# A change to a kernel

A Trainium2 kernel in raw Bass. Each change is traced through the code before it is run; then its result is given, and at the end why.

## The inputs

From the reference program:

~~~python
D_MODEL = 1024
BATCH = 1
SEQ = 256
DEPTH = 2
CTX_LEN = 256
GRID_W = 64
CHUNK = 64
CONV_W = 5
EPS = 1e-6
SSD_HEAD_DIM = 64
SSD_INNER = D_MODEL
SSD_HEADS = SSD_INNER // SSD_HEAD_DIM
SSD_GROUPS = 2
SSD_STATE = 128
SSD_CONV_DIM = SSD_INNER + 2 * SSD_GROUPS * SSD_STATE
GLA_HEADS = 4
GLA_KEY = D_MODEL // 2
GLA_VAL = D_MODEL
GLA_DK = GLA_KEY // GLA_HEADS
GLA_DV = GLA_VAL // GLA_HEADS
GLA_GATE_RANK = 16
GLA_GATE_NORM = 16.0
GDN_DK = 128
GDN_DV = 128
GDN_QK_HEADS = D_MODEL // GDN_DK
GDN_V_HEADS = 2 * GDN_QK_HEADS
GDN_KEY = GDN_QK_HEADS * GDN_DK
GDN_VAL = GDN_V_HEADS * GDN_DV
GDN_CONV_DIM = 2 * GDN_KEY + GDN_VAL
D_FF = ((8 * D_MODEL + 3 * 256 - 1) // (3 * 256)) * 256
EV_SPLITS = (SSD_INNER, SSD_CONV_DIM, SSD_HEADS, SSD_HEADS,
             GLA_KEY, GLA_KEY, GLA_VAL, GLA_VAL, GLA_GATE_RANK, GLA_GATE_RANK)
EV_IN = sum(EV_SPLITS)
EV_OUT = SSD_INNER + GLA_VAL
OD_IN = sum(OD_SPLITS)
OD_OUT = GDN_VAL
~~~

The reference program's inputs, by name, type and shape:

~~~text
x: float32 [1, 256, 1024]
c: float32 [1, 1024]
ctx: float32 [1, 256, 1024]
c_ctx: float32 [1024]
mod_w: float32 [2, 1024, 6144]
mod_b: float32 [2, 6144]
norm_mix: float32 [2, 1024]
norm_ffn: float32 [2, 1024]
ffn_w1: float32 [2, 1024, 2816]
ffn_w3: float32 [2, 1024, 2816]
ffn_w2: float32 [2, 2816, 1024]
ev_w_in: float32 [1, 1024, 5696]
ssd_conv_w: float32 [1, 5, 1536]
ssd_conv_b: float32 [1, 1536]
ssd_dt_bias: float32 [1, 2, 16]
ssd_a_log: float32 [1, 2, 16]
ssd_d: float32 [1, 16]
ssd_norm: float32 [1, 1024]
gla_gate_w: float32 [1, 2, 16, 512]
gla_gate_b: float32 [1, 2, 512]
gla_norm: float32 [1, 256]
ev_w_out: float32 [1, 2048, 1024]
od_w_in: float32 [1, 1024, 6208]
gdn_conv_w: float32 [1, 5, 4096]
gdn_dt_bias: float32 [1, 2, 16]
gdn_a_log: float32 [1, 2, 16]
gdn_norm: float32 [1, 128]
od_w_out: float32 [1, 2048, 1024]
final_norm: float32 [1024]
~~~

## The kernel

This version passes the check below. Parts that the changes do not touch are left out, as marked.

~~~python
from contextlib import ExitStack
import numpy as np
import concourse.bass as bass
from concourse import mybir
P = 128
F32 = mybir.dt.float32
ALU = mybir.AluOpType
ACT = mybir.ActivationFunctionType
AX_X = mybir.AxisListType.X
D = 1024
KC = D // P
CTX = 256
LAT = 256
T = CTX + LAT
TT = T // P
# ... lines 16 to 54 left out
NROW = 144
# ... lines 56 to 94 left out
def gdn_masks():
# ... lines 96 to 102 left out
    for ty in range(2):
        for h in range(2):
            d = h ^ ty
            rows = slice(64 * h, 64 * h + 64)
# ... lines 107 to 181 left out
def pack_weights(w):
# ... lines 183 to 188 left out
    def wide(mat, c0, n, kcs=(KC,)):
# ... lines 190 to 251 left out
def backbone(nc, x_in, w_in, cols_in, rows_in, gate_in, const_in, out):
    plan = make_plan()
    ctx = ExitStack()
    with ctx:
# ... lines 256 to 265 left out
        rows = sb("rows", [1, NROW])
        mod = sb("mod", [P, 2, 48, 2])
        gain = sb("gain", [P, 2, 2, KC, 2])
        wide = sb("wide", [P, 3, T])
        small = sb("small", [P, 1024])
        gl_tmp = sb("gl_tmp", [P, T])
# ... lines 272 to 274 left out
        ws = sb("ws", [P, 9216])
        arena = sb("arena", [P, 20480])
        extra = sb("extra", [P, 3072])
        psum = ctx.enter_context(nc.psum_tensor("psum", [P, 8, 512], F32))
# ... lines 279 to 284 left out
        def area(where, start, *dims):
            n = int(np.prod(dims))
            a = where[:, start:start + n]
            assert start + n <= where.shape[1], (start, dims)
            names = "abcd"[:len(dims)]
            if len(dims) == 1:
                return a
            kw = {names[i]: dims[i] for i in range(len(dims) - 1)}
            return a.rearrange(f"p ({' '.join(names)}) -> p {' '.join(names)}", **kw)
# ... lines 294 to 360 left out
        b_lane = area(small, 896, 4, 32)
        g_state = area(ws, 0, 2, V_H, P)
        g_inv = (area(ws, 4096, 32, 64), area(ws, 6144, 32, 64))
        g_r = (area(ws, 8192, 4, P), area(extra, 2560, 4, P))
        g_vn = area(ws, 8704, 4, P)
# ... lines 366 to 371 left out
        homes = ((ws[:, 0:2048], ws[:, 2048:4096], ws[:, 6144:8192]),
                 (extra[:, 0:2048], ws[:, 2048:4096], ws[:, 0:2048]),
                 (ring[:, 0, :], ring[:, 1, :], ring[:, 2, :]),
                 (extra[:, 0:2048], ring[:, 1, :], ring[:, 2, :]))
        def u_flat(b):
            return homes[b][0]
# ... lines 378 to 388 stand in the diff
            return rs_k[:, i * T:(i + 1) * T] if i < 8 else rs_q[:, (i - 8) * LAT:(i - 7) * LAT]
        def l2_src(i):
            return k1[:, i] if i < 8 else q1[:, i - 8]
# ... lines 392 to 397 stand in the diff
            return d, k, h, TILE_AT[d][k]
        def tiles_done(p):
# ... lines 400 to 408 left out
        def product_bank(n):
            return (item_banks(n)[1], n % 4 // 2 * 256) if n < 8 else (item_banks(n)[1], 0)
# ... lines 411 to 417 stand in the diff
            if i < 8:
                return 2 + i // 4, i % 4
# ... lines 420 to 430 left out
        MOD1_COPIED = {MOD1_SLOTS[m]: MOD1_EARLY + m // 2 for m in range(1, len(MOD1_SLOTS), 2)}
        MOD1_TAKEN = {i + 1: q for i, q in MOD1_COPIED.items()}
        assert len(MOD1_TAKEN) == len(MOD1_SLOTS) // 2
        OFF_FIRST = {12: 2, 20: 3}
        OFF_SECOND = {13: 2, 21: 3}
        OFF_TAKEN = {0: 1, 14: 2, 22: 3}
        def chunk(c):
            s, cc = c // 4, c % 4
            ty, ab = cc // 2, (0, 1, 1, 0)[cc]
            return ty, ab, 2 * s + ab, ty * 4 + 2 * s + ab
        def batch(b):
# ... lines 442 to 474 left out
        S = {n: sem(n) for n in """
            ab_ln ab_raw beta c_ready decay dt_ln dt_raw edge edge_sums eps_set final_ready gk
            gk_ln gk_raw gl_ready gla_att gla_exp gla_far gla_kdec gla_lv gla_masked gla_near gla_out
            gla_qk gla_scores gla_taken gla_zeroed h_ready hidden k_copied k_tok k_tok1 k_tr k_tr1 l2_ln l2_mul l2_rs
            l2_sq l2_sum merged mix_rs mix_transposed mixed banks_zeroed mod_columns mod_copied mod_rows mod_taken mod1_used rows_copied rows_spread rs scaled
            square square_used ssd_bc ssd_diag ssd_dt ssd_exp ssd_masked ssd_p ssd_pair ssd_r ssd_seg ssd_summed ssd_x ssd_y
            dt_copied dt_turned late_rows late_copied late_columns late_taken summed neg_eg beta_lanes inv_zeroed z_done z_taken z_ready
            """.split()}
        conv_sems = {stage: {n: sem(f"{n}_{stage}") for n in "conv padded silu tr tr_taken".split()}
                     for stage in ("xbc", "qkv")}
        s_masks = sem("gdn_masks_loaded")
# ... lines 486 to 492 stand in the diff
        def drained(eng, b):
            eng.wait_ge(s_drained[b % 4], b // 4 + 1)
        def in_order(eng, steps):
            counts = {}
            def own(ins, s):
                counts[id(s)] = counts.get(id(s), 0) + 1
                eng.wait_ge(s, counts[id(s)])
            def link(ins):
                own(ins.then_inc(steps, 1), steps)
# ... lines 502 to 516 left out
        def seg(s):
# ... lines 518 to 525 left out
        def _(sp):
# ... lines 527 to 529 left out
            sp.dma_start(rows[:, :], rows_in).then_inc(s_in, 16)
            sp.dma_start(const[:, 0:6, :], consts[:, 0:6, :]).then_inc(s_in, 16)
            sp.dma_start(const[:, NCONST - 1:NCONST, :], consts[:, NCONST - 1:NCONST, :]).then_inc(s_in, 16)
            for n, (ncol, kc, release) in enumerate(plan.blocks):
# ... lines 534 to 540 left out
                if n == out1:
# ... lines 542 to 548 left out
                    sp.wait_ge(G["inv"], 4)
# ... lines 550 to 552 left out
                if n >= FIRST + RING:
# ... lines 554 to 556 left out
                    else:
                        sp.wait_ge({"done": s_done, "used": s_used, "rows": S["late_rows"], "z": S["z_done"]}[kind], value)
# ... lines 559 to 563 left out
        def _(pe):
# ... lines 565 to 711 left out
                if q > 0:
                    pe.wait_ge(S["mod_taken"], q)
                mod_products(plan.stages["mod1"][q][0], 7).then_inc(S["mod_rows"], 1)
            def mod1_half(m):
                q, half = MOD1_EARLY + m // 2, m % 2
                if m == 0:
                    pe.wait_ge(G["inv"], 2)
                if half == 0:
                    pe.wait_ge(S["mod_copied"], q)
                pe.wait_ge(s_mod1[m % 2], 16 * (m // 2 + 1))
                w = mod1_home[:, m % 2, :].rearrange("p (c n) -> p c n", c=KC // 2)
                for c in range(KC // 2):
                    last = mm(psum[32 * c:32 * c + 2, BQ, :], csilu[:, half * KC // 2 + c, :], w[:, c, :],
# ... lines 725 to 736 left out
            def norm_sum(tag, c):
                lo = NORMS[tag][2] * CTX
                pe.wait_ge(S["square"], NORM_AT[tag][0] * KC + c + 1)
                mm(psum[:, 5, lo:T], ones, wide[:, c % 2, lo:T], start=(c == 0), stop=(c == KC - 1)).then_inc(S["square_used"], 1)
            def gemm_and_norm(stage, src, total, tag, meanwhile=None):
                for g in range(D // CB):
                    gemm(stage, g, src, total, lo=NORMS[tag][2] * CTX, meanwhile=meanwhile if g == 0 else None)
# ... lines 744 to 750 left out
            def conv_stage(stage):
                C = conv_sems[stage]
                info = CONVS[stage]
                for g in range(info["tiles"] // 2):
                    src = lambda c, s=span(stage, 2 * g): hT[:, c, s]
# ... lines 756 to 771 left out
            def transpose_conv(stage, t):
# ... lines 773 to 777 left out
                src = dest if dest is not None else conv_out[:, n % 2]
# ... lines 779 to 1024 left out
            def l2_sums(p):
                for i in (2 * p, 2 * p + 1):
# ... lines 1027 to 1029 left out
                    mm(psum[:, 4 + i % 2, l2_span(i)], ones, wide[:, i % 2, l2_span(i)]).then_inc(S["l2_sum"], 1)
            def key_rows(h):
                if h < 2:
                    pe.wait_ge(G["mul"], 8)
# ... lines 1034 to 1045 left out
            def gdn():
                def item(b, nl):
# ... lines 1048 to 1051 left out
                    dec = wide[:, n % 2, :].rearrange("p (u y) -> p u y", y=64)
                    if n == 0:
                        pe.wait_ge(S["l2_ln"], 16)
                        pe.wait_ge(S["l2_mul"], 8)
                        pe.wait_ge(conv_sems["qkv"]["tr_taken"], 16)
                    elif n == 20:
                        pe.wait_ge(G["inv"], 3)
                    if n > 8:
                        pe.wait_ge(G["exp"], n)
                    elif 2 <= n < 8:
                        pe.wait_ge(G["exp"], n - 1)
                    pe.wait_ge(G["dec"], n + 1)
# ... lines 1064 to 1071 left out
                    last.then_inc(G["seg"], 1)
# ... lines 1073 to 1075 left out
                    if n > 8:
                        pe.wait_ge(G["mul"], n)
                    elif n >= 2:
                        pe.wait_ge(G["mul"], n - 1)
# ... lines 1080 to 1091 left out
                                last = mm(psum[halves(h), PB, 64 * q:64 * q + 64], k1[:, hq, at:at + 64], q1[:, hq, at - CTX:at - CTX + 64])
                    last.then_inc(G["kk"], 1)
                def off_diagonal_first(b, halves_of=(0, 1)):
# ... lines 1095 to 1107 stand in the diff
                    base_r = bases(b)[0]
                    for hf in halves_of:
                        pe.wait_ge(G["z_copied"], 2 * b + hf + 1)
                        for u in range(16):
# ... lines 1112 to 1118 stand in the diff
                                else:
                                    last = mm(psum[rows, half_bank(b, hf), cols_], ru, zu)
                        last.then_inc(G["off"], 1)
                def solve(i):
                    c, g = i // 4, i % 4
                    ty, ab, j, e = chunk(c)
                    if g == 0 and c % 2 == 0:
                        pe.wait_ge(G["inv"], c // 2 + 1)
# ... lines 1127 to 1134 left out
                    for v in range(4):
                        for h in range(2):
                            rows = halves(h)
                            o, y = psum[rows, BX, v * P:(v + 1) * P], g_inv[ty][rows, 16 * ab + 4 * g + v, :]
# ... lines 1139 to 1158 left out
                def query_reads(i):
                    c, g = i // 4, i % 4
                    ty, ab, j, e = chunk(c)
                    if i == 16:
                        pe.wait_ge(S["l2_mul"], 16)
# ... lines 1164 to 1186 left out
                def outputs(i):
# ... lines 1188 to 1190 left out
                    pe.wait_ge(G["mask"], 4 if c < 6 else 8)
# ... lines 1192 to 1195 left out
                    for v in range(4):
                        for h in range(2):
                            rows = halves(h)
                            last = mm(psum[rows, BO, v * P:(v + 1) * P], att_unit(c // 2, 16 * ab + 4 * g + v)[rows], g_vn[rows, v, :])
# ... lines 1200 to 1211 left out
                        off_diagonal_first(0)
                off_diagonal_second(0)
                pe.wait_ge(S["k_tok1"], QK_H)
# ... lines 1215 to 1223 stand in the diff
                        reads(i + 1)
                    elif SUMMED < i < 30:
# ... lines 1226 to 1230 left out
                    if i in OFF_SECOND:
                        off_diagonal_second(OFF_SECOND[i], (0,))
                    if i in MOD1_TAKEN:
                        mod1_columns(MOD1_TAKEN[i])
                    for m in range(len(MOD1_SLOTS)):
                        if MOD1_SLOTS[m] == i:
# ... lines 1237 to 1242 stand in the diff
                        off_diagonal_second(OFF_SECOND[i], (1,))
                    if 15 <= i < 31:
# ... lines 1245 to 1249 left out
            mm(psum[:, 7, 0:NROW], ones[0:1, :], rows[0:1, :]).then_inc(S["rows_spread"], 1)
# ... lines 1251 to 1292 left out
        def _(act):
            link, own = in_order(act, steps["act"])
            def f(o, i, func, **kw):
                return nc.scalar.activation(o, i, func, **kw)
            def load_tables(n):
                nc.scalar.add_instruction(mybir.InstLoadActFuncSet(name=nc.get_next_instruction_name(), ins=[], outs=[], act_func_set_id=n))
            def mod_copy(q):
                b = out_of("mod0", q)
                act.wait_ge(s_done, b + 1)
                f(mod_row[:, q * 512:(q + 1) * 512], psum[:, b % 4, :], ACT.Copy).then_inc(s_drained[b % 4], 1)
                act.wait_ge(s_drained[b % 4], b // 4 + 1)
            def late_copy(q):
# ... lines 1305 to 1307 left out
                own(f(late_row, psum[:, 4, :], ACT.Copy).then_inc(S["late_copied"], 1), S["late_copied"])
            def mod1_copy(q, bank):
# ... lines 1310 to 1312 left out
                own(f(mod_piece, psum[:, bank, :], ACT.Copy).then_inc(S["mod_copied"], 1), S["mod_copied"])
            def norm(tag):
# ... lines 1315 to 1321 left out
                for c in range(KC):
# ... lines 1323 to 1326 left out
                    own(f(wide[:, c % 2, lo:T], xT[:, c, lo:T], ACT.Square).then_inc(S["square"], 1), S["square"])
# ... lines 1328 to 1331 left out
                own(f(wide[:, 2, lo:T], wide[:, 2, lo:T], ACT.Exp, scale=-0.5).then_inc(S["rs"], 1), S["rs"])
# ... lines 1333 to 1341 left out
            def conv_stage(stage):
# ... lines 1343 to 1360 left out
                for t in range(n_tiles):
# ... lines 1362 to 1368 left out
                    f(raw[:, t % 2, s0:s1, PAD:PAD + CTX], psum[:, b % 4, s0 * CTX:T].rearrange("p (s t) -> p s t", t=CTX), ACT.Copy).then_inc(s_drained[b % 4], 1)
# ... lines 1370 to 1389 left out
            def z_copy(fill):
                act.wait_ge(S["z_done"], fill + 1)
                g, f_ = fill // 2, fill % 2
                own(f(z0[:, 2 * f_:2 * f_ + 2, g * CB:(g + 1) * CB], psum[:, 2 + fill % 2, :].rearrange("p (a b) -> p a b", a=2),
                      ACT.Copy).then_inc(S["z_taken"], 1), S["z_taken"])
# ... lines 1395 to 1425 left out
            def mixed(tag, n_tiles, at, scale, dest, width):
                for t in range(n_tiles):
                    act.wait_ge(S["mix_transposed"], MIX_AT[tag][0] + t + 1)
                    own(f(dest[:, at + t, :], psum[:, 6 + t % 2, 0:width], ACT.Copy, scale=scale(t)).then_inc(S["mixed"], 1), S["mixed"])
            def keys_and_queries():
                for t in range(8):
# ... lines 1432 to 1435 left out
                    f(q0[:, :, t] if t < 4 else k0[:, :, t - 4], psum[:, b % 4, :].rearrange("p (a b) -> p a b", b=P),
                      ACT.Copy, scale=GLA_DK ** -0.5 if t < 4 else 1.0).then_inc(s_drained[b % 4], 1)
                    act.wait_ge(s_drained[b % 4], b // 4 + 1)
            def gla():
# ... lines 1440 to 1476 left out
                def far_copy(p):
# ... lines 1478 to 1481 left out
                    own(f(att0[:, n % 2].rearrange("p a b -> p (a b)"), psum[:, 1, 256 * (j % 2):256 * (j % 2) + 256], ACT.Copy).then_inc(S["gla_far"], 1), S["gla_far"])
# ... lines 1483 to 1529 left out
            def l2_squares(p):
                for i in (2 * p, 2 * p + 1):
                    if i - 1 > 0:
                        act.wait_ge(S["l2_sum"], i - 1)
                    own(f(wide[:, i % 2, l2_span(i)], l2_src(i), ACT.Square).then_inc(S["l2_sq"], 1), S["l2_sq"])
            def l2_scales(first):
# ... lines 1536 to 1540 left out
                own(f(r, r, ACT.Exp, scale=-0.5, bias=eps_col[:, 1:2] if first else 0.0).then_inc(S["l2_rs"], 1), S["l2_rs"])
# ... lines 1542 to 1548 left out
            def gdn():
                def item(b, nl):
                    n, t = item_no(b, nl), nl % 4
                    PA = item_banks(n)[0]
                    act.wait_ge(G["seg"], n + 1)
# ... lines 1554 to 1557 left out
                    else:
                        ins = f(att_ctx[:, 8 * t:8 * t + 8, :], psum[:, PA, :].rearrange("p (a b) -> p a b", b=64), ACT.Exp)
                    own(ins.then_inc(G["exp"], 1), G["exp"])
# ... lines 1561 to 1574 stand in the diff
                    s, ty, e0 = batch(b)
                    y = g_inv[ty]
                    for hf in range(2):
                        act.wait_ge(G["off"], 2 * b + hf + 1)
                        for h in range(2):
                            d = h ^ ty
                            rows = slice(64 * h + 32 * d, 64 * h + 32 * d + 32)
                            at = 32 * (1 - d)
                            ins = f(y[rows, 16 * hf:16 * hf + 16, at:at + 32],
                                    psum[rows, half_bank(b, hf), :].rearrange("p (u c) -> p u c", c=32), ACT.Copy, scale=-1.0)
                    own(ins.then_inc(G["inv"], 1), G["inv"])
                def key_rows(h):
                    act.wait_ge(S["k_tr1"], h + 1)
                    own(f(k_tok1[:, :, h * P:(h + 1) * P], psum[:, 6 + h % 2, :].rearrange("p (a b) -> p a b", a=TT),
                          ACT.Copy).then_inc(S["k_tok1"], 1), S["k_tok1"])
# ... lines 1590 to 1631 left out
                def squares(c, g):
                    act.wait_ge(G["o_taken"], 4 * (c - 4) + g + 1)
                    ab = chunk(c)[1]
                    for v in range(4 * g, 4 * g + 4):
                        link(f(wide[:, 0, 0:P], o1[:, ab, v * P:(v + 1) * P], ACT.Square,
# ... lines 1637 to 1640 left out
                act.wait_ge(S["l2_mul"], 8)
# ... lines 1642 to 1648 left out
                gate(1)
                for g in range(2, 6):
                    gate(g)
# ... lines 1652 to 1670 stand in the diff
                        read_scaled(i + 1)
                    if slot_item(i):
# ... lines 1673 to 1678 stand in the diff
                    if i in OFF_SECOND:
                        inverse(OFF_SECOND[i], 1)
                    if i in OFF_TAKEN:
                        inverse_off(OFF_TAKEN[i])
# ... lines 1683 to 1700 left out
            for i in range(2):
# ... lines 1702 to 1705 left out
                f(dtT[:, half], psum[32:64, b % 4, 0:CTX], ACT.Copy).then_inc(s_drained[b % 4], 1)
                act.wait_ge(s_drained[b % 4], b // 4 + 1)
            own(f(stat[:, 0:1], stat[:, 0:1], ACT.Copy).then_inc(S["gl_ready"], 1), S["gl_ready"])
            own(f(stat[:, 1:2], stat[:, 1:2], ACT.Copy).then_inc(S["dt_copied"], 1), S["dt_copied"])
# ... lines 1710 to 1727 left out
        def _(dve):
            link, own = in_order(dve, steps["dve"])
            V = nc.vector
            def tt(o, a, b, op):
                return V.tensor_tensor(o, a, b, op)
# ... lines 1733 to 1738 left out
            def bc(a, axis, n):
                sh = list(a.shape)
                sh.insert(axis, n)
                return a.unsqueeze(axis).to_broadcast(sh)
# ... lines 1743 to 1751 left out
            def late_taken(q):
                at = 4 * (MOD_FIRST + q)
                dve.wait_ge(S["late_columns"], q + 1)
                own(tt(mod[:, 0, at:at + 4], psum[:, 5, 0:8].rearrange("p (a b) -> p a b", b=2),
                       bc(cl("mod_b", at, 4), 2, 2), ALU.add).then_inc(S["late_taken"], 1), S["late_taken"])
            def mod1_taken(q):
                dve.wait_ge(S["mod_columns"], q + 2)
                own(tt(mod[:, 1, 4 * q:4 * q + 4], psum[:, 7, 0:8].rearrange("p (a b) -> p a b", b=2),
                       bc(cl("mod_b", 48 + 4 * q, 4), 2, 2), ALU.add).then_inc(S["mod_taken"], 1), S["mod_taken"])
            def norm(tag):
                i, which, s_lo = NORMS[tag]
                dve.wait_ge(S["rs"], NORM_AT[tag][0] + 1)
                for c in range(KC):
                    for s in range(s_lo, 2):
                        x, r, h = xT[:, c, seg(s)], wide[:, 2, seg(s)], hT[:, c, seg(s)]
                        if tag == "fin":
                            own(stt(x, x, cl("final", c), r, ALU.mult, ALU.mult).then_inc(S["final_ready"], 1), S["final_ready"])
# ... lines 1769 to 1772 left out
                        own(stt(h, x, gain[:, i, which, c, s:s + 1], r, ALU.mult, ALU.mult).then_inc(S["scaled"], 1), S["scaled"])
            def l2_scaled(tiles):
                dve.wait_ge(S["l2_rs"], 1)
                for i in tiles:
                    a = l2_src(i)
                    own(tt(a, a, l2_rs(i), ALU.mult).then_inc(S["l2_mul"], 1), S["l2_mul"])
            def l2_taken(p):
                for i in (2 * p, 2 * p + 1):
                    dve.wait_ge(S["l2_sum"], i + 1)
                    own(copy(l2_rs(i), psum[:, 4 + i % 2, l2_span(i)]).then_inc(S["l2_ln"], 1), S["l2_ln"])
            def conv_stage(stage):
                C = conv_sems[stage]
                info = CONVS[stage]
                def evac(t):
# ... lines 1787 to 1790 left out
                    src = psum[:, 6 + n % 2, :].rearrange("p (a b) -> p a b", a=TT)
# ... lines 1792 to 1795 left out
                    own(copy(dest, src).then_inc(C["tr_taken"], 1), C["tr_taken"])
                own(V.memset(ws[:, 0:1040], 0.0).then_inc(C["padded"], 1), C["padded"])
                for t in range(info["tiles"]):
# ... lines 1799 to 1824 left out
                    if stage == "qkv" and t == 6:
                        dve.wait_ge(S["edge"], 2)
                        own(ts(neg_eg, eg, -1.0, None, ALU.mult).then_inc(S["neg_eg"], 1), S["neg_eg"])
# ... lines 1828 to 1834 left out
            def ssd():
# ... lines 1836 to 1841 left out
                for g in range(SSD_G):
                    for d in DIRS:
                        own(tt(g_mask[:, d, g], psum[:, g, :].rearrange("p (a b) -> p a b", a=TT), bc(upto_incl[d], 1, TT), ALU.mult).then_inc(S["ssd_masked"], 1), S["ssd_masked"])
# ... lines 1845 to 1848 left out
                def inputs(m):
                    d, k = m // 3, m % 3
                    j = TILE_AT[d][k]
                    own(tt(xw[m % 2], per_head(x0[:, j]), bc(edge[:, j, d * 16:d * 16 + 16], 2, SSD_P), ALU.mult).then_inc(S["ssd_x"], 1), S["ssd_x"])
                def scores(w):
# ... lines 1854 to 1861 left out
                    own(tt(p_seg[:, w % 2], e_seg[:, w % 2], g_dt[:, w % 2], ALU.mult).then_inc(S["ssd_p"], 1), S["ssd_p"])
                def add_diag(q):
# ... lines 1864 to 1866 left out
                    own(tt(y, y, psum[:, 6 + q % 2, :], ALU.add).then_inc(S["ssd_summed"], 1), S["ssd_summed"])
                def accumulate(v):
# ... lines 1869 to 1877 left out
                    if k == 3:
                        own(tt(y, y, ytmp, ALU.add).then_inc(S["ssd_y"], 1), S["ssd_y"])
# ... lines 1880 to 1883 left out
                    own(tt(st0[:, g], st0[:, g], psum[:, 0, :], ALU.add).then_inc(S["ssd_y"], 1), S["ssd_y"])
# ... lines 1885 to 1898 left out
                own(tt(y0, y0, z0, ALU.mult).then_inc(S["summed"], 1), S["summed"])
# ... lines 1900 to 1902 left out
                for t in range(8):
                    y = y0[:, :, t * P:(t + 1) * P]
                    own(tt(y, y, bc(group_rs[:, :, t // 4], 2, P), ALU.mult).then_inc(S["merged"], 1), S["merged"])
            def gate_taken(j):
                dve.wait_ge(S["gk_ln"], j + 1)
                own(stt(gk[:, j], psum[:, 4:6, :], 0.0, gtmp.rearrange("p (a b) -> p a b", a=2), ALU.min, ALU.subtract).then_inc(S["gk"], 1), S["gk"])
            def gla():
# ... lines 1910 to 1918 left out
                def weigh(p):
# ... lines 1920 to 1924 left out
                    for b in range(LEV):
                        n = 1 << b
                        o = e[:, b].rearrange("p h (k u i) -> p (h k) u i", u=2, i=n)
                        src = bass.AP(low.tensor, low.offset, [low.ap[0], [2 * n, P // n], [to_high + n, 2], [1, n]])
# ... lines 1929 to 1950 left out
                def attention(p):
# ... lines 1952 to 1954 left out
                    own(tt(near[:, :, 0:NEAR * 32], psum[:, 0, 0:2 * NEAR * 32].rearrange("p (h c) -> p h c", h=2),
                           bc(near_mask[d], 1, 2), ALU.mult).then_inc(S["gla_masked"], 1), S["gla_masked"])
                    if k % 2 == 0:
                        V.tensor_reduce(near[:, :, NEAR * 32:], near[:, :, 0:NEAR * 32].rearrange("p h (l c) -> p h c l", c=32), AX_X, ALU.add)
                    else:
                        if n > 0:
                            dve.wait_ge(S["gla_att"], n)
                        own(V.tensor_reduce(near_sum, near.rearrange("p h (l c) -> p h c l", c=32), AX_X, ALU.add).then_inc(S["gla_near"], 1), S["gla_near"])
                    if k < 3:
                        kd = kdec0[:, p % 3]
                        dve.wait_ge(S["gla_exp"], LEVEL_UNITS * (p + 1))
                        own(tt(kd, kd, k_tok0[:, j, h0 * P:(h0 + 2) * P], ALU.mult).then_inc(S["gla_kdec"], 1), S["gla_kdec"])
# ... lines 1967 to 1969 left out
                own(V.memset(psum[:, 1, :], 0.0).then_inc(S["gla_zeroed"], 1), S["gla_zeroed"])
# ... lines 1971 to 2007 left out
            def ffn(i):
                lo = i * CTX
                for g in range(D_FF // CB):
                    for ff in range(2):
# ... lines 2012 to 2015 left out
                        tt(hidden[:, t, lo:T], gate_act[:, t % 4, lo:T], psum[:, b % 4, lo:T], ALU.mult).then_inc(s_drained[b % 4], 1)
                        dve.wait_ge(s_drained[b % 4], b // 4 + 1)
                        own(ts(stat[:, 31:32], stat[:, 31:32], 0.0, None, ALU.mult).then_inc(S["hidden"], 1), S["hidden"])
                residual(f"dn{i}", i, 1)
            def gdn():
                def item(b, nl):
                    n, t = item_no(b, nl), nl % 4
                    PB, first = product_bank(n)
                    dve.wait_ge(G["exp"], n + 1)
                    dve.wait_ge(G["kk"], products_of(n))
                    if nl < 4:
                        u = u_flat(b)[:, 512 * t:512 * t + 512].rearrange("p (x v c) -> p x v c", v=2, c=32)
                        ins = tt(u, u, bc(psum[:, PB, first:first + 256].rearrange("p (x c) -> p x c", c=32), 2, 2), ALU.mult)
                    else:
                        for i in range(2):
                            a = att_half(b, t, i).rearrange("p (h v c) -> p h v c", v=2, c=64)
                            ins = tt(a, a, bc(psum[:, PB, 128 * i:128 * i + 128].rearrange("p (h c) -> p h c", c=64), 2, 2), ALU.mult)
                    own(ins.then_inc(G["mul"], 1), G["mul"])
                def to_lanes(b):
# ... lines 2035 to 2041 stand in the diff
                    for k in ks:
                        w = 32 - k
                        tmp = lane_tmp[:, 0:k * w].rearrange("p (r c) -> p r c", c=w)
                        link(tt(tmp, bc(lane_m[:, k, 0:k], 2, w), bc(lane_r[:, k, k:32], 1, k), ALU.mult))
                        link(tt(lane_r[:, 0:k, k:32], lane_r[:, 0:k, k:32], tmp, ALU.subtract))
                def from_lanes(b):
# ... lines 2048 to 2064 stand in the diff
                            stt(st, st, g_last[:, 1 ^ ty, e, v:v + 1], psum[:, BS[1], v % 4 * P:(v % 4 + 1) * P], ALU.mult, ALU.add)
                        dve.wait_ge(G["s_scaled"], i - 3)
                    for d in DIRS:
# ... lines 2068 to 2070 left out
                        elif d == 0:
                            ins = tt(st, st, psum[:, BS[d], :], ALU.add)
                    own(ins.then_inc(G["s"], 1), G["s"])
                def add_values(i):
# ... lines 2075 to 2078 left out
                    for v in range(4):
                        at = (4 * g + v) * P
                        ins = stt(g_r[i % 2][:, v], psum[:, BR, v * P:(v + 1) * P], neg_eg[:, e, 4 * g + v:4 * g + v + 1],
                                  v1[:, j, at:at + P], ALU.mult, ALU.add)
# ... lines 2083 to 2090 left out
                def collect_reads(i):
# ... lines 2092 to 2094 left out
                    for v in range(4):
                        at = (4 * g + v) * P
                        o = o1[:, ab, at:at + P]
                        ins = stt(o, psum[:, BQ, v * P:(v + 1) * P], eg[:, e, 4 * g + v:4 * g + v + 1], o, ALU.mult, ALU.add)
                    own(ins.then_inc(G["q_taken"], 1), G["q_taken"])
                def collect(i):
# ... lines 2101 to 2106 left out
                    own(tt(o, o, psum[:, BO, :], ALU.add).then_inc(G["o_taken"], 1), G["o_taken"])
                for nl in range(4):
                    item(0, nl)
                to_lanes(0)
# ... lines 2111 to 2120 stand in the diff
                        add_values(i + 1)
                    if i >= 24:
                        collect_reads(i)
                    if i in TO_LANES:
                        to_lanes(TO_LANES[i])
                    eliminate(*slot_steps(i))
# ... lines 2127 to 2143 left out
            own(V.memset(psum[:, 0:5, :], 0.0).then_inc(S["banks_zeroed"], 1), S["banks_zeroed"])
            link(V.memset(eps_col[:, 0:1], EPS))
            own(V.memset(eps_col[:, 1:2], float(np.log(GDN_DK ** -0.5))).then_inc(S["eps_set"], 1), S["eps_set"])
# ... lines 2147 to 2155 left out
            own(tt(dt, psum[:, 7, 0:128].rearrange("p (a b) -> p a b", a=TT), bc(row_bc[:, 0:32], 1, TT), ALU.add).then_inc(S["dt_raw"], 1), S["dt_raw"])
            dve.wait_ge(S["dt_ln"], 1)
            link(stt(dt, dt, 0.0, tmp128, ALU.max, ALU.add))
            own(stt(da, dt, -1.0, bc(a_exp[:, 0:32], 1, TT), ALU.mult, ALU.mult).then_inc(S["decay"], 1), S["decay"])
# ... lines 2160 to 2168 left out
            for ty in range(2):
                for h in range(2):
                    d, rows = h ^ ty, halves(h)
# ... lines 2172 to 2179 left out
            for ty in range(2):
                for h in range(2):
                    d, rows = h ^ ty, halves(h)
# ... lines 2183 to 2186 left out
            own(V.transpose(b_lane.rearrange("p a b -> p (a b)"), beta.rearrange("p a b -> p (a b)")).then_inc(S["beta_lanes"], 1), S["beta_lanes"])
# ... lines 2188 to 2194 left out
        def _(pool):
            link, own = in_order(pool, steps["pool"])
            G_ = nc.gpsimd
            def tt(o, a, b):
                return G_.tensor_tensor(o, a, b, ALU.mult)
            def bc(a, axis, n):
                sh = list(a.shape)
                sh.insert(axis, n)
                return a.unsqueeze(axis).to_broadcast(sh)
            pool.wait_ge(S["decay"], 1)
            pool.wait_ge(conv_sems["xbc"]["tr_taken"], 10)
            for u in range(32):
                w, d = u // 2, u % 2
                at = d * 16 + w % 4 * 4
                if u > 1:
                    pool.wait_ge(S["ssd_seg"], u - 1)
                own(tt(g_decay[:, d], bc(da[:, w // 4, at:at + 4], 2, P), bc(upto_incl[d], 1, 4)).then_inc(S["ssd_r"], 1), S["ssd_r"])
# ... lines 2212 to 2218 stand in the diff
                    link(G_.memset(lane_r_flat(b), 0.0))
                    own(G_.tensor_copy(lane_r_flat(b)[:, 0:1024:33], b_lane[:, 2 * ty + s]).then_inc(G["r_init"], 1), G["r_init"])
                def item(b, nl):
# ... lines 2222 to 2233 stand in the diff
                    pool.wait_ge(G["mul"], n + 1)
                    for i in range(2):
                        a = att_half(b, t, i).rearrange("p (u c) -> p u c", c=64)
                        ins = tt(a, a, bc(g_upto[ty], 1, 4))
                    own(ins.then_inc(G["mask"], 1), G["mask"])
# ... lines 2239 to 2241 left out
                lanes_init(0)
                item(0, 2)
# ... lines 2244 to 2263 stand in the diff
                        mask(*slot_item(i))
            pool.wait_ge(S["beta_lanes"], 1)
# ... lines 2266 to 2269 left out
def kernel(**inputs):
# ... lines 2271 to 2274 left out
    arrays = {"x": xT, "w": pack_weights(w), "cols": pack_columns(w), "rows": pack_rows(w),
# ... lines 2276 to 2284 left out
~~~

## The check

Each version is built for the chip and then run in the instruction-level simulator with its race detector on. The run must end, and the outputs must be finite and agree with the reference within bounds. A version can fail by a data race, a semaphore race, a deadlock, NaN or inf, wrong values, a read of memory that it has not written, or a refusal by the build. The simulator fills memory that was never written with NaN and refuses most reads of bytes that still belong to an earlier tile. The race detector takes semaphore waits and drains, with what follows from them, as order. Queue order serves between TensorE's matmuls and transposes, except in the row-tile case below; on another engine it does not order a compute instruction's write after an earlier compute instruction's read, whatever the distance. It also counts as data races, when nothing orders them, two engines on one PSUM bank and 32-partition quadrant, reads included; two matmuls from different row tiles of one tiling mode into one bank and quadrant; and two Pool instructions in which different Q7 cores both read or both write the same 16 partitions, the cores being counted from each operand's start partition. A wait on an engine's compute instruction covers its earlier compute instructions. Most reads of SBUF or PSUM bytes last written under another tensor's name are refused, padding included.

## Change 1, to the kernel above

~~~diff
--- before.py
+++ after.py
@@ -378,11 +378,19 @@
         def u_part(b):
             return u_flat(b).rearrange("p (a x u c) -> p a x u c", a=4, x=2, u=8)
         def lanes(b):
+            if b == 1:
+                return area(ws, 8192, 32, 32), area(extra, 2048, 32, 32)
             return area(homes[b][1], 0, 32, 32), area(homes[b][1], 1024, 32, 32)
         def lane_r_flat(b):
-            return homes[b][1][:, 1024:2048]
+            return extra[:, 2048:3072] if b == 1 else homes[b][1][:, 1024:2048]
         def bases(b):
+            if b == 1:
+                return area(ws, 8192, 32, 32), u_part(1)[:, :, 0]
             return area(homes[b][2], 0, 32, 32), area(homes[b][2], 1024, 32, 32)
+        def turned(b, m):
+            return bases(b)[1][:, m // 8, m % 8] if b == 1 else bases(b)[1][:, m]
+        def z_home(b, hf):
+            return extra[:, 2560:3072] if (b, hf) == (1, 1) else wide[:, 2 if b == 1 else 1 + hf, :]
         rs_k = arena[:, 16384:20480]
         rs_q = ws[:, 4096:6144]
         def l2_rs(i):
@@ -392,6 +400,7 @@
         def l2_span(i):
             return slice(0 if i < 8 else CTX, T)
         lane_tmp = gl_tmp[:, 0:256]
+        pool_tmp = gl_tmp[:, 256:512]
         att_ctx = v1[:, 0:2, :].rearrange("p a b -> p (a b)").rearrange("p (m l) -> p m l", l=64)
         def pair_at(p):
             d, k, h = p % 2, p // 2 % 4, p // 8 * 2
@@ -411,7 +420,7 @@
         def products_of(n):
             return min(n + 1, 4) if n < 8 else n - 3
         def half_bank(b, hf):
-            return ((4, 5), (7, 3), (0, 1), (0, 1))[b][hf]
+            return ((4, 5), (7, 2), (0, 1), (0, 1))[b][hf]
         def item_no(b, nl):
             return 4 * b + nl if nl < 4 else 12 + 4 * (b - 2) + nl
         def slot_item(i):
@@ -486,7 +495,7 @@
         s_x = sem("stream_loaded")
         s_levels = sem("level_masks_loaded")
         G = {n: sem(f"gdn_{n}") for n in """
-            dec seg exp kk mul mask r_init r_out z z_copied off inv diag
+            dec seg exp kk mul mask r_init laned eliminated r_out z z_copied off inv diag
             ks r v_added x vs_taken vn_taken sd s s_scaled q q_scaled q_taken o o_taken
             """.split()}
         block = ctx.enter_context(nc.Block())
@@ -1095,13 +1104,12 @@
                     pe.wait_ge(G["r_out"], b + 1)
                     if b >= 2:
                         pe.wait_ge(G["mul"], item_no(b, 7) + 1)
-                    base_t = bases(b)[1]
                     for hf in halves_of:
                         for u in range(16):
                             m = 16 * hf + u
                             for p in (0, 64):
                                 last = mm(psum[p + 32:p + 64, half_bank(b, hf), 32 * u:32 * u + 32],
-                                          u_part(b)[p:p + 32, m // 8, 1, m % 8], base_t[p:p + 32, m])
+                                          u_part(b)[p:p + 32, m // 8, 1, m % 8], turned(b, m)[p:p + 32])
                         last.then_inc(G["z"], 1)
                 def off_diagonal_second(b, halves_of=(0, 1)):
                     s, ty, e0 = batch(b)
@@ -1112,7 +1120,7 @@
                             m = 16 * hf + u
                             for h in range(2):
                                 rows = slice(64 * h + 32, 64 * h + 64)
-                                zu, ru = wide[rows, 1 + hf, 32 * u:32 * u + 32], base_r[rows, m]
+                                zu, ru = z_home(b, hf)[rows, 32 * u:32 * u + 32], base_r[rows, m]
                                 cols_ = slice(32 * u, 32 * u + 32)
                                 if h ^ ty == 0:
                                     last = mm(psum[64 * h:64 * h + 32, half_bank(b, hf), cols_], zu, ru)
@@ -1215,9 +1223,10 @@
                 for g in range(4, 8):
                     drained(pe, out_of("z1", g))
                 off_diagonal_first(1)
-                off_diagonal_second(1)
                 for i in range(32):
                     solve(i)
+                    if i == 3:
+                        pe.wait_ge(G["inv"], 2)
                     if i > 16:
                         outputs(i - 1)
                     if 3 <= i <= SUMMED:
@@ -1237,6 +1246,8 @@
                             mod1_half(m)
                     if i < 28:
                         state_steps(i)
+                    if i == 0:
+                        off_diagonal_second(1)
                     if i in OFF_FIRST:
                         off_diagonal_first(OFF_FIRST[i], (1,))
                     if i in OFF_SECOND:
@@ -1561,14 +1572,17 @@
                 def z_copies(b):
                     for hf in range(2):
                         act.wait_ge(G["z"], 2 * b + hf + 1)
-                        own(f(wide[:, 1 + hf, :], psum[:, half_bank(b, hf), :], ACT.Copy).then_inc(G["z_copied"], 1), G["z_copied"])
+                        own(f(z_home(b, hf), psum[:, half_bank(b, hf), :], ACT.Copy).then_inc(G["z_copied"], 1), G["z_copied"])
                 def inverse(b, h):
                     s, ty, e0 = batch(b)
                     y = g_inv[ty]
                     src = bases(b)[h ^ ty]
                     for i in range(2):
                         rows = slice(64 * h + 32 * i, 64 * h + 32 * i + 32)
-                        ins = f(y[rows, :, 32 * i:32 * i + 32], src[rows], ACT.Copy)
+                        to = y[rows, :, 32 * i:32 * i + 32]
+                        if b == 1 and h ^ ty == 1:
+                            to = to.rearrange("p (a u) c -> p a u c", a=4)
+                        ins = f(to, src[rows], ACT.Copy)
                     if h == 1:
                         own(ins.then_inc(G["diag"], 1), G["diag"])
                 def inverse_off(b):
@@ -1652,19 +1666,14 @@
                     key_rows(2 * g - 4)
                     key_rows(2 * g - 3)
                 gate(6)
-                act.wait_ge(S["inv_zeroed"], 1)
                 act.wait_ge(G["r_out"], 1)
                 z_copies(0)
+                act.wait_ge(S["inv_zeroed"], 1)
                 inverse(0, 0)
                 inverse(0, 1)
                 gate(7)
+                inverse_off(0)
                 load_tables(LOG_EXP)
-                inverse_off(0)
-                act.wait_ge(S["inv_zeroed"], 2)
-                act.wait_ge(G["r_out"], 2)
-                z_copies(1)
-                inverse(1, 0)
-                inverse(1, 1)
                 for i in range(32):
                     take(i)
                     if 3 <= i < SUMMED - 1:
@@ -1673,6 +1682,15 @@
                         item(*slot_item(i))
                     if 4 <= i < 28:
                         scale_state(i)
+                    if i == 0:
+                        z_copies(1)
+                    if i == 1:
+                        act.wait_ge(S["inv_zeroed"], 2)
+                        act.wait_ge(G["r_out"], 2)
+                        inverse(1, 0)
+                    if i == 2:
+                        inverse(1, 1)
+                        inverse_off(1)
                     if i in OFF_FIRST:
                         z_copies(OFF_FIRST[i])
                         inverse(OFF_FIRST[i], 0)
@@ -2035,7 +2053,11 @@
                     s, ty, e0 = batch(b)
                     lane_m = lanes(b)[0]
                     link(V.transpose(lane_m.rearrange("p c r -> p (c r)"), u_part(b)[:, :, 0].rearrange("p a u c -> p c a u")))
-                    link(tt(lane_m, lane_m, bc(b_lane[:, 2 * ty + s], 1, 32), ALU.mult))
+                    ins = tt(lane_m, lane_m, bc(b_lane[:, 2 * ty + s], 1, 32), ALU.mult)
+                    if b == 1:
+                        own(ins.then_inc(G["laned"], 1), G["laned"])
+                        return
+                    link(ins)
                     dve.wait_ge(G["r_init"], b + 1)
                 def eliminate(b, ks):
                     lane_m, lane_r = lanes(b)
@@ -2048,17 +2070,18 @@
                     lane_r = lanes(b)[1]
                     base_r, base_t = bases(b)
                     if b == 1:
-                        dve.wait_ge(G["z"], 2)
+                        dve.wait_ge(G["eliminated"], 1)
                     elif b == 3:
                         dve.wait_ge(G["inv"], 3)
-                    V.transpose(base_t.rearrange("p m r -> p r m"), lane_r)
+                    if b == 1:
+                        V.transpose(base_t.rearrange("p a u r -> p r a u"), lane_r)
+                    else:
+                        V.transpose(base_t.rearrange("p m r -> p r m"), lane_r)
                     own(V.transpose(base_r.rearrange("p m c -> p c m"), lane_r.rearrange("p r c -> p c r")).then_inc(G["r_out"], 1), G["r_out"])
                 def update(i):
                     c, g = i // 4, i % 4
                     ty, ab, j, e = chunk(c)
                     dve.wait_ge(G["sd"], i + 1)
-                    if i == 0:
-                        dve.wait_ge(G["diag"], 2)
                     if c > 0:
                         for v in range(4 * g, 4 * g + 4):
                             st = g_state[:, 1, v]
@@ -2111,10 +2134,12 @@
                 eliminate(0, range(31, 24, -1))
                 for nl in range(4):
                     item(1, nl)
+                to_lanes(1)
                 eliminate(0, range(24, 0, -1))
                 from_lanes(0)
-                to_lanes(1)
-                eliminate(1, range(31, 0, -1))
+                dve.wait_ge(S["l2_rs"], 2)
+                l2_scaled(range(8, 16))
+                own(V.memset(g_inv[0].rearrange("p a b -> p (a b)"), 0.0).then_inc(S["inv_zeroed"], 1), S["inv_zeroed"])
                 from_lanes(1)
                 for i in range(32):
                     if SUMMED - 1 <= i < 31:
@@ -2212,7 +2237,7 @@
             def gdn():
                 def lanes_init(b):
                     s, ty, e0 = batch(b)
-                    if b > 0:
+                    if b > 1:
                         pool.wait_ge(G["r_out"], b)
                     if b == 2:
                         pool.wait_ge(s_done, out_of("z1", 7) + 1)
@@ -2222,12 +2247,23 @@
                     s, ty, e0 = batch(b)
                     n, t = item_no(b, nl), nl % 4
                     if n in (8, 20):
-                        pool.wait_ge(G["off"], 4 if n == 8 else 6)
+                        pool.wait_ge(G["off"], 2 if n == 8 else 6)
                     if n >= 2:
                         pool.wait_ge(G["seg"], n - 1)
                     v = 8 * (t % 2)
                     own(tt(wide[:, n % 2, :].rearrange("p (u y) -> p u y", y=64), bc(das[:, e0 + t // 2, v:v + 8], 2, 64),
                            bc((g_span if nl < 4 else g_upto)[ty], 1, 8)).then_inc(G["dec"], 1), G["dec"])
+                def eliminate(b):
+                    lane_m, lane_r = lanes(b)
+                    for k in range(31, 0, -1):
+                        w = 32 - k
+                        tmp = pool_tmp[:, 0:k * w].rearrange("p (r c) -> p r c", c=w)
+                        link(tt(tmp, bc(lane_m[:, k, 0:k], 2, w), bc(lane_r[:, k, k:32], 1, k)))
+                        ins = G_.tensor_tensor(lane_r[:, 0:k, k:32], lane_r[:, 0:k, k:32], tmp, ALU.subtract)
+                        if k > 1:
+                            link(ins)
+                        else:
+                            own(ins.then_inc(G["eliminated"], 1), G["eliminated"])
                 def mask(b, nl):
                     s, ty, e0 = batch(b)
                     n, t = item_no(b, nl), nl % 4
@@ -2244,20 +2280,17 @@
                 item(0, 3)
                 for nl in range(4):
                     item(1, nl)
-                pool.wait_ge(S["l2_mul"], 8)
-                pool.wait_ge(S["l2_rs"], 2)
-                for i in range(8, 16):
-                    a = l2_src(i)
-                    tt(a, a, l2_rs(i)).then_inc(S["l2_mul"], 1)
-                pool.wait_ge(S["l2_mul"], 16)
-                own(G_.memset(g_inv[0].rearrange("p a b -> p (a b)"), 0.0).then_inc(S["inv_zeroed"], 1), S["inv_zeroed"])
                 lanes_init(1)
-                pool.wait_ge(G["inv"], 1)
-                own(G_.memset(g_inv[1].rearrange("p a b -> p (a b)"), 0.0).then_inc(S["inv_zeroed"], 1), S["inv_zeroed"])
-                lanes_init(2)
+                pool.wait_ge(G["laned"], 1)
+                eliminate(1)
                 for i in range(32):
                     if slot_item(i):
                         item(*slot_item(i))
+                    if i == 0:
+                        pool.wait_ge(G["inv"], 1)
+                        G_.memset(g_inv[1].rearrange("p a b -> p (a b)"), 0.0).then_inc(S["inv_zeroed"], 1)
+                        pool.wait_ge(S["inv_zeroed"], 2)
+                        lanes_init(2)
                     if i in TO_LANES and i > 4:
                         lanes_init(TO_LANES[i])
                     if slot_item(i) and slot_item(i)[1] >= 4:
~~~

### Trace

1. The diff, hunk by hunk.
- Homes, batch 1: `lanes(1)` becomes ws[8192:9216] and extra[2048:3072]. `bases(1)` becomes ws[8192:9216] and `u_part(1)[:, :, 0]`. z goes to wide[:,2] and extra[2560:3072].
- `pool_tmp` = gl_tmp[256:512].
- `half_bank(1)`: (7,3) to (7,2).
- New semaphores `laned`, `eliminated`.
- PE: `turned`, `z_home`; `off_diagonal_second(1)` moves into trip 0; a wait `inv` 2 is added in trip 3.
- ACT: `z_home`, a 4-D inverse copy, the `inv_zeroed` wait after `z_copies(0)`, batch 1's copies and inverses in trips 0 to 2.
- DVE: `to_lanes(1)` earlier and returning early; the `diag` wait is dropped; query scaling and the g_inv[0] memset arrive.
- Pool: `eliminate(1)`; the `off` wait at n=8 goes from 4 to 2; the g_inv[1] memset and `lanes_init(2)` move to trip 0.

2. Space and shapes. ws is 9216 wide, so 8192+1024 ends exactly at its edge; extra is 3072, and 2048+1024 ends at its edge. In `eliminate`, k*w = k(32-k) peaks at 256, which fits `pool_tmp`. `u_part` is [p,4,2,8,32]; its x=0 half is [p,4,8,32] and m = 8a+u, matching `turned`'s m//8, m%8. These close.

3. Is the 4-D transpose output legal? `V.transpose(base_t.rearrange("p a u r -> p r a u"), lane_r)` has partition plus three free dims, 32x4x8 elements, against 32x32 in. `to_lanes` already gives the same call a 2-D output with a 4-D input "p c a u", so unequal ranks and three free dims are accepted there. Walk order r, then m, agrees with the old "p r m". In `inverse`, h^ty == 1 for ty=1 means h=0, and the destination is split as (a u), equal in shape to the source.

4. Batch 1's elimination. DVE: items (1,0..3), each with `own`; the transpose into ws[8192:9216], linked; the multiply, +1 `laned`, own wait. Pool: `lanes_init(1)` links the memset and waits on `r_init`; `wait_ge(G["laned"], 1)`; then k=31: tmp 31x1, link, subtract, link; k=16: 256 elements; k=1: 1x31, +1 `eliminated`. Every Pool step waits on the one before, and all operands start at partition 0, so the Q7-core hazard in the Trainium skill's GPSIMD engine reference does not arise. DVE `from_lanes(1)` waits `eliminated` 1, then overwrites lane_m with base_r and u's x=0 half with base_t. The old readers, DVE's transpose and Pool's tts, are finished.

5. Does `lanes_init(1)`, without its `r_out` wait, overwrite something live? That wait guarded ws[2048:4096], batch 0's lanes; the new target is extra[2048:3072]. Pool has by then waited `seg` 6 in item 7. Printed tenants there are g_r[1] from the loop and z_home(1,1). Earlier tenants of extra, ws[8192:] and gl_tmp[256:] lie in left-out lines; nothing printed shows a clash.

6. Query scaling on DVE. Waits: `l2_rs` 2, then tiles 8 to 15, each with `own`. DVE's counter stands at 8, so targets are 9 to 16, now from one engine only. The g_inv[0] memset (ws[4096:6144], over rs_q) follows `l2_mul` 16. `inv_zeroed`: DVE makes it 1. Pool's second increment follows `inv` 1, which ACT gives after waiting `inv_zeroed` 1, so the increments are ordered. ACT's second l2 scale is in unseen lines; the old order had it ahead of ACT's `inv_zeroed` wait, and `r_out` 1 precedes the new DVE wait. No cycle appears.

7. z copies. z_copies(0) to wide[:,1], wide[:,2] needs `z`, a PE count after `r_out`; the removed preceding `inv_zeroed` wait guarded only g_inv[0], and it still precedes `inverse(0,0)`. z_copies(1) writes wide[:,2]: ACT passed `off` 2 in `inverse_off(0)`, so off_second(0)'s reads are over. extra[2560:3072] was lane_r; `z` 3 follows `r_out` 2, so both transposes have read it. Item n=8 overwrites wide[:,0] after `off` 2, n=9 wide[:,1]; batch 1's z is in neither. The lowered wait is enough.

8. Loop order, trip 0. PE: off_first(1) (`z` 3, 4), solve(0), state_steps(0), then off_second(1) needing `z_copied` 3 and 4. ACT: take(0), item 8, z_copies(1). Does ACT's item 8 need a PE item issued after off_second? The PE item call is in left-out lines; the gap before `OFF_SECOND` has room for it. Pool trip 0: item 8 (`off` 2), `inv` 1, memset, `inv_zeroed` 2, lanes_init(2) with `r_out` 2. ACT trip 1 waits `inv_zeroed` 2; trip 2 gives `diag` 2 and `inv` 2 after `off` 4. PE trip 3 waits `inv` 2 after solve(3), which does not feed ACT's trip 2 backwards. No cycle on the printed lines.

9. Does anything overwrite base_r or z during trips 0 to 2? ws[8192:8704] is g_r[0], ws[8704:9216] is g_vn, extra[2560:] is g_r[1]. `outputs`, the printed reader of g_vn, starts at item 16. `reads(i + 1)` and `read_scaled(i + 1)` start at trip 3. On ACT, trip 3 follows `inverse_off(1)`, which waited `off` 4, and inverse(1,1) was covered by `diag`. On PE, the trip-3 `inv` 2 wait precedes reads(4). Whether take(0..2) touches g_vn is not printed.

10. The dropped `diag` wait. bases(1) used to be ws[0:2048], under g_state. Now it is not. Remaining batch 0 readers of ws[0:4096] are PE's off_first(0), earlier on PE than the `sd` that update(0) waits for, and DVE's own linked or `own`ed steps. Closed.

11. PSUM. Banks 7 and 2 stay live from off_first(1) until ACT's trip 2. Banks 0 to 3 are drained of z1 before off_first(1). Bank 7's mod1 use is behind `inv` 2 in `mod1_half`. The first reads are behind the trip-3 wait, which suits a read bank of 2. The values of BX, BS and the item banks are left out; moving from 3 to 2 fits a bank 3 in use early. The Trainium skill's PSUM page makes any two engines on one bank and quadrant at once an error, so this carries risk, though no clash is printed.

12. g_inv[1] is zeroed after `inv` 1, thus after base reads of ws[6144:8192], and solved only at c=2 behind `inv` 2. u_flat(3) reuses extra[0:2048]; PE's reads of it ended by `z` 4, ACT's by `diag` 2.

13. Forecast: no printed line gives a fault. The riskiest new access is z and base_r lying on g_r and g_vn during trips 0 to 2; the `inv` 2 wait in PE's trip 3 and ACT's `off` 4 wait close it. Remaining doubt is in hidden banks and earlier tenants. It should pass, with a data race as the likeliest failure.

Verdict before the run: it passes the check (chance of passing: 70 in 100).

### Result

The version failed with a data race.

~~~text
RaceCondition: Single-core race (core 0)
WRITE(ws_sb) without proper synchronization with prior op WRITE(ws_sb) which is Pool instruction #113, but this WRITE is only synchronized with Pool instructions through #112.
Prior Instruction I-13747 :  PL Memset wait:S[gdn_inv]>=1 out=[dt.float32@ws_sb_set+6144:[[9216, 128], [1, 2048]]] mode=Const constant=0  update:S[inv_zeroed]++1
Current Instruction I-9424 : ACT Activation wait:S[gdn_off]>=3 out=[dt.float32@ws_sb_set+301056:[[9216, 32], [64, 16], [1, 32]]] in=[dt.float32@psum_set+134656:[[4096, 32], [1, 512]], 0, -1, 0] func=ActivationFunctionType.Copy 
~~~

## Trying a fix

The earlier operation is Pool's memset of g_inv[1], ws[6144:8192], behind `inv` 1. The later is an ACT write at 301056 = 32*9216 + 6144: partition 32 of g_inv[1], columns 0 to 31. Its wait `off` >= 3 = 2*1+0+1 is `inverse_off(1)`, hf 0, h 0. The unchanged `OFF_TAKEN = {0: 1, 14: 2, 22: 3}` still makes that call in trip 0, before trip 1 waits for `inv_zeroed` 2. The added `inverse_off(1)` in trip 2 makes it a second time. So one call lacks the order after the memset, and `inv` counts batch 1 twice, releasing `inv` 2 waits early and shifting later ones. The repair must leave one call, after the zeroing and both diagonal copies. Trip 2 has that place, so the table's entry for trip 0 must go.

~~~diff
--- before.py
+++ after.py
@@ -443,5 +443,5 @@
         OFF_FIRST = {12: 2, 20: 3}
         OFF_SECOND = {13: 2, 21: 3}
-        OFF_TAKEN = {0: 1, 14: 2, 22: 3}
+        OFF_TAKEN = {14: 2, 22: 3}
         def chunk(c):
             s, cc = c // 4, c % 4
~~~

ACT now writes g_inv[1] only after `inv_zeroed` 2, and `inv` again rises once per batch: 2 in trip 2, then 3 and 4. PE's trip 3 wait is satisfiable after solve(2). The remaining risks are that `inv` 2 now comes later, so a left-out early slot of `mod1_half(0)` could deadlock, and that longer-lived banks 7 and 2 or g_vn in the unprinted `take` could show a hidden race. The defect itself is plain, so passing is more likely than not. Chance of passing: 76 in 100.

The patched version deadlocked.

~~~text
DeadlockException: Deadlock detected!
simulate(): machine quiescent with 12 timeline(s) still parked — deadlock:
  Core 0: PE waits for ACT, ACT waits for PE.
  Core 0: PE is stuck at I-5072 (EventSemaphore, just before kernel.py:575): gdn_inv (Sem231) is 1 and must be >= 2. ACT I-9453 (Activation, kernel.py:1307) would add 1, but comes 12 instructions after I-9437, where ACT is stuck; 2 more instructions would add to it.
  Core 0: ACT is stuck at I-9437 (Activation, kernel.py:1307): gdn_x (Sem236) is 2 and must be >= 3. PE I-5091 (Matmult, kernel.py:575) would add 1, but comes 17 instructions after I-5072, where PE is stuck; 29 more instructions would add to it.
  Core 0: DVE is stuck at I-12465 (TensorCopy, kernel.py:1756): gdn_sd (Sem239) is 1 and must be >= 2. PE I-5082 (Matmult, kernel.py:575) would add 1, but comes 9 instructions after I-5072, where PE 
~~~

### A second try, on top of the first

The first cause held: the memset race is gone, and the early second count of `inv` had hidden this wait. The message shows PE wanting `inv` 2 with `x` at 2 and `sd` at 1: past solve(1), before state_steps(1), thus in trip 1. The only printed `inv` 2 wait that fits is `mod1_half`'s for m == 0, likely slot 1. ACT has finished trip 1, `inverse(1, 0)` included, and stands in take(2) for `x` 3, which solve(2) gives. The added `if i == 2:` puts the increment of `inv` behind that take, closing the cycle. A repair that keeps PE's wait where it is must give `inv` 2 before take(2). Dropping PE's wait would rest on the unprinted BQ and bank 7's users; moving both calls into ACT's trip 1 keeps that guard.

~~~diff
--- before.py
+++ after.py
@@ -1689,5 +1689,4 @@
                         act.wait_ge(G["r_out"], 2)
                         inverse(1, 0)
-                    if i == 2:
                         inverse(1, 1)
                         inverse_off(1)
~~~

The deadlocked run already brought ACT through `inverse(1, 0)` in trip 1. `inverse(1, 1)` needs nothing more, and `off` 4 comes from PE's trip 0 after `z_copied` 4, so `inv` 2 arrives while PE waits in trip 1. Batch 1's banks and bases are only released sooner, and the count still rises once per batch. What remains is an unprinted race on bank 2, or on earlier tenants of the new homes, later in the run. Chance of passing: 80 in 100.

The patched version passed the check.

The run confirms both repairs in simulation; the patched version was not run on a chip. It cures both faults: one `inverse_off(1)` remains, behind `inv_zeroed` 2 and ahead of take(2). It gives up the spreading of batch 1's copies over trip 2. That `mod1_half`'s first slot is 1 was inferred, as `MOD1_SLOTS` and `take` are left out.

## Why change 1 failed

The rule is order by semaphore wait, and it comes from the check; the Trainium skill's architecture page calls unsynchronised access to the same memory a real hazard. Before the change, `inv_zeroed` 2 was awaited ahead of the loop, so the table's trip-0 call was safe. That call also gave `inv` 2 before take(1), so no wait of PE's for `inv` 2 in trip 1 could close a cycle through take(2).

The second fault has its own rule: a wait is met only if the increment it asks for does not itself depend on work queued behind the wait. With the trip-0 call gone and the other in trip 2, it did.

On a chip the order of the memset and the early write is truly open, but trip 2 rewrites the block, and the extra `inv` releases later waits early. Harm is unclear, not run.

The trace in hindsight. Step 8 went wrong. It ran trip 0 on ACT as "take(0), item 8, z_copies(1)" and had trip 2 give `inv` 2, assuming the diff's new call was the only `inverse_off(1)`. The kernel's lines `if i in OFF_TAKEN:` / `inverse_off(OFF_TAKEN[i])`, which the diff does not touch, and the printed table with key 0 show another.

Four steps inherit the error. Step 9 lets PE's trip-3 `inv` 2 wait stand for trip 2's work, and step 13 names that wait among its closing lines, but the trip-0 call already makes `inv` 2. Step 13's "no printed line gives a fault" is false too, since the table and its dispatch are printed. Step 12 checks the zeroing of `g_inv[1]` against old reads and the solve, never against ACT's early write. Step 11 keeps bank 7 live until ACT's trip 2 and puts its mod1 use behind `inv` 2, a count that the trip-0 call reaches first.

Step 8 also found "No cycle on the printed lines", though of PE's waits for `inv` 2 it tested only the one in trip 3. Step 11 names the `inv` 2 wait in `mod1_half`, but no step asks in which trip it falls. Since `MOD1_SLOTS` is left out, that should have stood as an open doubt about a deadlock.

Step 6 orders the two `inv_zeroed` increments soundly, but does not ask which ACT writes precede the second. Counting `inv` would also have shown the extra call: five calls of `inverse_off` for four batches.

To carry over. When a call moves to another trip of a loop that also dispatches calls through a table, look up the table's entry for that argument and count the calls. Check that each one is ordered after the earlier accesses to the bytes it writes, such as the buffer's zeroing. Then list every wait on the semaphore it raises, and check that none that needs its increment stands ahead of work which the moved call needs.
